# A change to a kernel

A Trainium2 kernel in raw Bass. Each change is traced through the code before it is run; then its result is given, and at the end why.

## The inputs

From the reference program:

~~~python
D_MODEL = 1024
BATCH = 1
SEQ = 1024
DEPTH = 1
DEC_BATCH = 8
DEC_SEQ = 1
PAST_LEN = 8192
PAGE_SIZE = 128
D_SC = D_MODEL
SC_CONV = 3
D_INNER = 2 * D_MODEL
SSM_HEADDIM = 64
SSM_HEADS = D_INNER // SSM_HEADDIM
SSM_GROUPS = 8
SSM_HPG = SSM_HEADS // SSM_GROUPS
SSM_STATE = 128
SSM_CONV = 4
SSM_CONV_DIM = D_INNER + 2 * SSM_GROUPS * SSM_STATE
SSM_CHUNK = 128
N_EXP_GROUPS = 4
EXP_PER_GROUP = 8
N_EXPERTS = N_EXP_GROUPS * EXP_PER_GROUP
TOP_K_INNER = 2
D_EXPERT = 512
MOE_BLOCK = 128
ALPHA = (2.0 * DEPTH) ** 0.25
BETA = (8.0 * DEPTH) ** -0.25
LN_EPS = 1e-5
RMS_EPS = 1e-5
IN_SIZES = (D_SC, D_SC, D_SC, D_INNER, SSM_CONV_DIM, SSM_HEADS, D_MODEL, D_MODEL)
IN_COLS = sum(IN_SIZES)
kernel_name = 'hybrid_shortconv_ssd_hmoe_step'
~~~

The reference program's inputs, by name, type and shape:

~~~text
x_prompt: float32 [1, 1024, 1024]
x_sample: float32 [8, 1, 1024]
state_ssm: float32 [1, 8, 32, 64, 128]
state_ssm_conv: float32 [1, 8, 3, 4096]
state_sc_conv: float32 [1, 8, 2, 1024]
c_prompt: float32 [1, 1024]
c_sample: float32 [8, 1024]
ln_in_g: float32 [1024]
ln_in_b: float32 [1024]
w_ada: float32 [1, 1024, 6144]
b_ada: float32 [1, 6144]
w_in: float32 [1, 1024, 11296]
conv_sc_w: float32 [1, 3, 1024]
w_sc_out: float32 [1, 1024, 1024]
conv_ssm_w: float32 [1, 4, 4096]
conv_ssm_b: float32 [1, 4096]
dt_bias: float32 [1, 32]
a_log: float32 [1, 32]
d_skip: float32 [1, 32]
ssm_norm_g: float32 [1, 2048]
w_ssm_out: float32 [1, 2048, 1024]
w_o: float32 [1, 1024, 1024]
ln_mix_g: float32 [1, 1024]
ln_mix_b: float32 [1, 1024]
w_route_g: float32 [1, 1024, 4]
b_route_g: float32 [1, 4]
w_route_e: float32 [1, 1024, 32]
b_route_e: float32 [1, 32]
w_moe_13: float32 [1, 32, 1024, 1024]
w_moe_2: float32 [1, 32, 512, 1024]
ln_ffn_g: float32 [1, 1024]
ln_ffn_b: float32 [1, 1024]
~~~

## The kernel

This version passes the check below. Parts that the changes do not touch are left out, as marked.

~~~python
from contextlib import ExitStack
import concourse.bass as bass
from concourse import mybir
F32 = mybir.dt.float32
F32R = mybir.dt.float32r
I32 = mybir.dt.int32
ALU = mybir.AluOpType
ACT = mybir.ActivationFunctionType
AX = mybir.AxisListType
ds = bass.ds
P = 128
D = 1024
KD = D // P
SEQ = 1024
NS = 8
TOK = SEQ + NS
TILES = SEQ // P
SUB = TOK // 3
D_INNER = 2 * D
GROUPS = 8
HEADS = 32
HPG = HEADS // GROUPS
HD = 64
N = 128
CHUNKS = SEQ // P
# ... lines 26 to 28 left out
ALPHA = 2.0 ** 0.25
# ... lines 30 to 37 left out
EXPERTS, EGROUPS, PER_GROUP, D_EXP = 32, 4, 8, 512
BLOCKS = 48
OVER = BLOCKS - EXPERTS
PAIRS = EXPERTS // 2
ROWS_S = 29
ROWS_C = 21
MODW = 6 * D
MROWS = NS + 1
class Steps:
    def __init__(self, eng, sem):
        self.eng, self.sem, self.n, self.turn, self.per = eng, sem, 0, None, 0
    def did(self, ins):
        ins.then_inc(self.sem, 1)
        self.n += 1
    def settle(self):
        if self.turn is None:
            self.eng.wait_ge(self.sem, self.n)
        else:
            self.eng.wait_ge(self.sem, self.turn * self.per + self.n)
    def enter(self, turn, per):
        self.turn, self.per, self.start = turn, per, self.n
    def leave(self, turns):
        assert self.n - self.start == self.per, f"steps per turn: {self.n - self.start}"
        self.n = self.start + turns * self.per
        self.turn = None
def widen(ap, axis, count):
    v = ap.unsqueeze(axis)
    shape = list(v.shape)
    shape[axis] = count
    return v.to_broadcast(shape)
def build(nc, t, o):
    (y_prompt, y_sample, p_ssm, p_ssm_conv, p_sc_conv, s_ssm, s_ssm_conv, s_sc_conv) = o
    ctx = ExitStack()
    with ctx:
        def sem(name):
            return ctx.enter_context(nc.semaphore(name))
        ARENA = 53200 - KD * TOK - 8
        one = ctx.enter_context(nc.sbuf_tensor("one", [P, 8], F32))
        with nc.sbuf_tensor("u_whole", [P, KD * TOK], F32) as whole:
            u_whole = whole
        u_lo_f = ctx.enter_context(nc.sbuf_tensor("u_lo", [P, KD * TOK], F32R))
        with nc.sbuf_tensor("arena", [P, ARENA], F32) as whole:
            arena = whole
# ... lines 81 to 83 left out
        S0 = W0 + 6 * KD * P
        V2 = S0 + KD * TOK
        P0 = V2 + KD * TOK
        P1 = W0 + 3 * D
        with ExitStack() as moe:
            x_parts = moe.enter_context(nc.sbuf_tensor("x_parts", [P, 6 * D], F32R))
            moe.enter_context(nc.sbuf_tensor("below_we_parts", [P, S0 - 6 * D], F32))
            we_parts = moe.enter_context(nc.sbuf_tensor("we_parts", [P, V2 - S0 + 4 * D], F32R))
        YH = KD * SUB
        with ExitStack() as out_b:
            out_b.enter_context(nc.sbuf_tensor("below_yb_left", [P, PR0], F32))
            yb_left = [out_b.enter_context(nc.sbuf_tensor(f"yb_left{x}", [P, YH], F32R)) for x in range(3)]
            out_b.enter_context(nc.sbuf_tensor("below_w_third", [P, D], F32))
            w_third = out_b.enter_context(nc.sbuf_tensor("w_third", [P, 2 * D], F32R))
            out_b.enter_context(nc.sbuf_tensor("below_yb_right", [P, V2 - W0 - 3 * D], F32))
            yb_right = [out_b.enter_context(nc.sbuf_tensor(f"yb_right{x}", [P, YH], F32R)) for x in range(3)]
        u_hi_f = ctx.enter_context(nc.sbuf_tensor("u_hi", [P, PR0], F32R))
        w_pairs = ctx.enter_context(nc.sbuf_tensor("w_pairs", [P, YST0 - PR0], F32R))
        ctx.enter_context(nc.sbuf_tensor("below_w_odd", [P, P1 - YST0], F32))
        w_odd = ctx.enter_context(nc.sbuf_tensor("w_odd", [P, 2 * D], F32R))
# ... lines 104 to 110 stand in the diff
        mod_dram = nc.dram_tensor("mod_dram", (MROWS, MODW), F32, kind="Internal").ap()
        cum_dram = nc.dram_tensor("cum_dram", (GROUPS * CHUNKS * HPG * P,), F32, kind="Internal").ap()
        u2_dram = nc.dram_tensor("u2_dram", (TOK, D), F32, kind="Internal").ap()
        yb_dram = nc.dram_tensor("yb_dram", (2 * GROUPS, P, TOK), F32, kind="Internal").ap()
        rows_dram = nc.dram_tensor("rows_dram", (2 * TOK, D), F32, kind="Internal").ap()
# ... lines 116 to 132 left out
        ident = keep.take(P)
        tri = keep.take(P)
        stri = keep.take(P)
        ones = keep.take(P)
        ones_avg = keep.take(P)
        epsc = keep.take(1)
# ... lines 139 to 145 left out
        cum_t = keep.take(GROUPS * CHUNKS * HPG)
        wend = keep.take(GROUPS * CHUNKS * HPG)
        decay = keep.take(GROUPS * CHUNKS * HPG)
        dta_g = keep.take(GROUPS * CHUNKS * HPG)
        dt_s = keep.take(16 * NS)
# ... lines 151 to 156 stand in the diff
        HS0 = S0 + 10 * TOK
        late = (YST0, HS0, HS0 + 2 * D)
        wada += [arena[:, late[x % 3]:late[x % 3] + 2 * D] for x in range(2 * KD)]
        CSC0, TAIL0 = HS0 + 4 * D + 512, K0 - 40 - 512
        r0 = Room(S0, S0 + 8 * TOK + SEQ // 2)
# ... lines 162 to 183 left out
        spread = arena[0:NS, D0 + 256:D0 + 256 + 512]
# ... lines 185 to 231 left out
        x1 = arena[:, PR0:X1_END].rearrange("p (i d) -> p i d", i=TILES + 1)
# ... lines 233 to 245 left out
        NI = TILES + 1
# ... lines 247 to 262 left out
        NBX = BLOCKS + 2
# ... lines 264 to 281 left out
        w_his = [we_parts[:, x:x + 2 * D] for x in w_at]
        w_los = [we_parts[:, x + 2 * D:x + 4 * D] for x in w_at]
        yo = u2
        g2_p, ffn_g, ffn_b = wflat[3:6]
        g2_s = arena[0:NS, K0 + 5 * P + 1:K0 + 5 * P + 1 + D]
        dest_i = r3.take(2 * NI).bitcast(I32)
        wts = r3.take(2 * NI)
        tok_of = r3.take(NBX).bitcast(I32)
        plan = r3.take(NBX + 1)[0:1].bitcast(I32)
        idx2 = r3.take(2).bitcast(I32)
        dst_of = r3.take(NBX).bitcast(I32)
        dst2 = r3.take(2).bitcast(I32)
        spare = r3.take(1)
# ... lines 295 to 306 stand in the diff
        mod_done, mod_added, mod_stored = sem("mod_done"), sem("mod_added"), sem("mod_stored")
        cols_turned, cols_copied = sem("cols_turned"), sem("cols_copied")
        var_ready, std_ready = sem("var_ready"), sem("std_ready")
        x0_ready = sem("x0_ready")
        stage_stored = sem("stage_stored")
        x0_stored = sem("x0_stored")
        x_turned, ut_ready, ut_s_ready = sem("x_turned"), sem("ut_ready"), sem("ut_s_ready")
# ... lines 314 to 320 stand in the diff
        proj_done, raw_ready, tails_done, tail_copied, tail_stored = (
            sem("proj_done"), sem("raw_ready"), sem("tails_done"), sem("tail_copied"), sem("tail_stored"))
# ... lines 323 to 332 left out
        act_ln, fin_step = sem("act_ln"), sem("fin_step")
# ... lines 334 to 346 left out
        rank_done, onehot_ready, slots_done, routed = sem("rank_done"), sem("onehot_ready"), sem("slots_done"), sem("routed")
        finw_landed = sem("finw_landed")
        wraw_landed = [sem(f"wraw_landed{j}") for j in range(6)]
        whi_ready, wlo_ready, wparts_used = sem("whi_ready"), sem("wlo_ready"), sem("wparts_used")
        xg_landed = [sem(f"xg_landed{i}") for i in range(2)]
        idx_ready = sem("idx_ready")
        xg_turned, xthi_ready, xt_ready = sem("xg_turned"), sem("xthi_ready"), sem("xt_ready")
        sig_ready, h_ready = sem("sig_ready"), sem("h_ready")
# ... lines 355 to 365 stand in the diff
        HALF = SEQ // 2
        STEPS = [(u, part) for u in range(4) for part in range(3)] + [(4, 0), (4, 1), (5, 0), (5, 1), (4, 2), (5, 2)]
# ... lines 368 to 382 left out
        w13_v = t["w_moe_13"][0].rearrange("e (k p) c -> p (e k) c", p=P)
# ... lines 384 to 388 left out
        def slot_no(n, j):
            return j if isinstance(n, int) and n == 0 else n * 6 + (j - 2)
        block = ctx.enter_context(nc.Block())
        @block.sync
        def _(sp):
            def load_x(i):
# ... lines 395 to 401 stand in the diff
                    sp.wait_ge(mod_done, q - (2 if q >= 11 else 3))
# ... lines 403 to 408 left out
            def load_unit(u, col):
                sp.dma_start(wslot[u], w_in_v[:, :, ds(col, P)]).then_inc(w_landed[u], 16)
# ... lines 411 to 425 left out
            for dst, src in small:
                sp.dma_start(dst, src).then_inc(small_landed, 16)
# ... lines 428 to 598 left out
            def load_w13(j, x, expert):
                sp.dma_start(wraw[j].rearrange("p (k c) -> p k c", k=2),
                             w13_v[:, ds(expert * KD + 2 * x, 2), :]).then_inc(wraw_landed[j], 16)
            def load_w2(x, expert):
                sp.dma_start(wraw[2 + x].rearrange("p (k c) -> p k c", k=2),
                             w2_v[:, ds(expert * 4 + 2 * x, 2), :]).then_inc(wraw_landed[2 + x], 16)
# ... lines 605 to 610 left out
            for x, j in enumerate((0, 1, 4, 5)):
                sp.wait_ge(wlo_ready, x + 1)
                load_w13(j, x, 1)
            sp.wait_ge(routed, 1)
            extra = sp.value_load(plan[:, NBX:NBX + 1], min_val=0, max_val=OVER // 2)
            def expert_of(n):
                return sp.value_load(plan[:, ds(n, 1)], min_val=0, max_val=EXPERTS - 1)
            def pair_turn(i):
                for b in range(2):
                    n = i * 2 + (b + 2)
                    before, expert = (n - 1, n) if isinstance(i, int) else (expert_of(n - 1), expert_of(n))
                    for j in range(6):
                        sp.wait_ge(wlo_ready, i * 12 + (6 * b + 5 + j))
                        if j in (2, 3):
                            load_w2(j - 2, before)
                        else:
                            load_w13(j, j if j < 2 else j - 2, expert)
            for i in range(PAIRS - 2):
                pair_turn(i)
            with sp.Fori(0, extra + 1) as i:
# ... lines 631 to 639 stand in the diff
                             (ffn_g, t["ln_ffn_g"][0].partition_broadcast(P)),
                             (ffn_b, t["ln_ffn_b"][0].partition_broadcast(P))):
                sp.dma_start(dst, src).then_inc(finw_landed, 16)
            def load_rows(i):
# ... lines 644 to 664 stand in the diff
        @block.gpsimd
        def _(pool):
            st = Steps(pool, pool_step)
            st.did(pool.memset(ones, 1.0))
# ... lines 669 to 681 left out
            for i in range(TILES + 1):
                pool.wait_ge(x0_ready, i + 1)
                rows = P if i < TILES else NS
                pool.dma_start(tile_rows(x0_dram, i), xr[i][0:rows, :]).then_inc(x0_stored, 16)
            def low(g, u):
                pool.wait_ge(unit_high, g * 6 + (u + 1))
                pool.tensor_tensor(pair_lo[u % 3], wslot[u], pair_hi[u % 3].bitcast(F32),
                                   ALU.subtract).then_inc(unit_split, 1)
# ... lines 690 to 743 left out
            def gather(b, column, skip):
                pool.indirect_dma_start(xg[b], None, u2_dram, bass.IndirectOffsetOnAxis(ap=column, axis=0),
                                        **skip).then_inc(xg_landed[b], 16)
            def scatter(b):
                pool.indirect_dma_start(rows_dram, bass.IndirectOffsetOnAxis(ap=dst2[:, b:b + 1], axis=0), yo[b], None,
                                        bounds_check=2 * TOK - 1, oob_is_err=False).then_inc(rows_stored[b], 16)
            def carry_wait(carries_before):
# ... lines 751 to 761 stand in the diff
                    scatter(1 - b)
            pool.wait_ge(routed, 1)
            extra = pool.value_load(plan[:, NBX:NBX + 1], min_val=0, max_val=OVER // 2)
            carry_wait(None)
            for b in range(2):
                gather(b, tok_of[:, b:b + 1], {})
            for b in range(2):
                expert_turn(b, b)
# ... lines 770 to 785 stand in the diff
            act.wait_ge(ct_turned, 1)
# ... lines 787 to 789 left out
            def std(i):
                rows = P if i < TILES else NS
                act.wait_ge(var_ready, i + 1)
                act.activation(mv[0:rows, i, 2:3], mv[0:rows, i, 1:2], ACT.Sqrt,
                               bias=epsc[0:rows, :]).then_inc(std_ready, 1)
            def u_left(i):
                act.wait_ge(cols_copied, 4)
                act.wait_ge(x_turned, i + 1)
                for k in range(4):
                    src = x_banks[i % 2][0][:, k * P:(k + 1) * P]
                    last = act.activation(uT[:, k, i * P:(i + 1) * P], src, ACT.Identity,
                                          bias=shift_t[:, k, NS:MROWS], scale=scale_t[:, k, NS:MROWS])
                last.then_inc(ut_ready, 1)
            def u_high(i):
# ... lines 804 to 806 left out
                act.activation(u_hi[:, :, at], uT[:, :, at], ACT.Copy).then_inc(u_hi_ready, 1)
            for i in range(TILES + 1):
                std(i)
            def high(g, u):
                act.wait_ge(w_landed[u], g * 16 + 16)
                act.activation(pair_hi[u % 3], wslot[u], ACT.Copy).then_inc(unit_high, 1)
# ... lines 813 to 835 left out
            def silu(g, u, half):
                at = slice(HALF, TOK) if half else slice(0, HALF)
                act.wait_ge(conv_done, g * 8 + (4 * half + u + 1))
                act.activation(proc[u][:, at], proc[u][:, at], ACT.Silu).then_inc(silu_done, 1)
# ... lines 840 to 995 left out
            def short(i, first):
                for h in range(2):
                    v = 3 * h
                    for part in range(3):
# ... lines 1000 to 1002 left out
                        act.activation(scb[h][:, part * SUB:(part + 1) * SUB],
                                       banks[3 * (v % 2) + part][:, 0:SUB], ACT.Copy).then_inc(sc_copied, 1)
                    for part in range(3):
# ... lines 1006 to 1008 left out
                        act.activation(sbb[h][:, part * SUB:(part + 1) * SUB],
                                       banks[3 * (v % 2) + part][:, 0:SUB], ACT.Copy).then_inc(sb_copied, 1)
                    act.wait_ge(tail2_done, i * 2 + (h + 1))
                    act.activation(tail_sc[:, ds((i * 2 + h) * P, P)], bank6[0:10, h * P:(h + 1) * P],
                                   ACT.Copy).then_inc(tail2_copied, 1)
# ... lines 1014 to 1019 left out
            for i in range(TILES + 1):
                rows = P if i < TILES else NS
                act.wait_ge(var_ready, TILES + 2 + i)
                act.activation(mv2[0:rows, i % 2, 2:3], mv2[0:rows, i % 2, 1:2], ACT.Sqrt,
                               bias=epsc[0:rows, :]).then_inc(std_ready, 1)
                act.wait_ge(u2_turned, i + 1)
                for half in range(2):
                    src = banks[4 + half].rearrange("p (k t) -> p k t", k=4)[:, :, 0:rows]
                    dst = u2t[i % 2][:, 512 * half:512 * half + 512].rearrange("p (k t) -> p k t", k=4)[:, :, 0:rows]
# ... lines 1029 to 1033 left out
            act.activation(grp_t, grp_d, ACT.Exp).then_inc(route_e, 1)
            act.wait_ge(route_d, 2)
# ... lines 1036 to 1049 stand in the diff
                act.wait_ge(xg_turned, n * 2 + (half + 1))
                act.activation(xt_hi[b][:, 512 * half:512 * half + 512], bank6, ACT.Copy).then_inc(xthi_ready, 1)
            def silu(b, n):
                act.wait_ge(wparts_used, n * 6 + 4)
                act.activation(hm[b], banks[2 * b][:, :], ACT.Silu).then_inc(sig_ready, 1)
            def h_high(b, n):
                act.wait_ge(ht_turned, n + 1)
                act.activation(ht_hi[b], bank7, ACT.Copy).then_inc(hthi_ready, 1)
            def out_rows(b, n, used, stored):
                act.wait_ge(wparts_used, used)
                if not (isinstance(stored, int) and stored == 0):
# ... lines 1061 to 1067 stand in the diff
                w_high(n, 3)
# ... lines 1069 to 1074 stand in the diff
                w_high(n + 1, 1)
            act.wait_ge(logits_done, 1)
            act.wait_ge(u2_stored[0], 80)
            act.wait_ge(u2_stored[1], 64)
            for j in range(3):
                w_high(0, j)
            act.wait_ge(routed, 1)
            extra = act.value_load(plan[:, NBX:NBX + 1], min_val=0, max_val=OVER // 2)
# ... lines 1083 to 1085 left out
            w_high(0, 3)
            x_high(1, 1, 1)
            w_high(1, 0)
            w_high(1, 1)
            expert_turn(1, 1, 0)
# ... lines 1091 to 1117 stand in the diff
                dve.bn_aggr(mv[0:rows, i, 0:2], stats[0:rows, i, :]).then_inc(var_ready, 1)
                dve.wait_ge(std_ready, i + 1)
                st.did(dve.reciprocal(mv[0:rows, i, 3:4], mv[0:rows, i, 2:3]))
                st.settle()
                dve.tensor_scalar(x, x, mv[0:rows, i, 0:1], mv[0:rows, i, 3:4], ALU.subtract,
# ... lines 1123 to 1131 left out
            src = bank6[:, 0:KD * (ROWS_C + 2)].rearrange("p (k r) -> p k r", k=KD)
# ... lines 1133 to 1143 left out
            for half in range(2):
                dve.wait_ge(cols_turned, 2 + half)
                src = banks[1 + half][:, 0:16 * ROWS_S].rearrange("p (k r) -> p k r", k=16)
# ... lines 1147 to 1238 left out
            dve.tensor_tensor(dta_g.rearrange("p (g c r) -> p g c r", **gcr),
                              dt_g.rearrange("p (g c r) -> p g c r", **gcr),
                              widen(alog.rearrange("p (g r) -> p g r", g=GROUPS), 2, CHUNKS),
                              ALU.mult).then_inc(dta_ready, 1)
            dve.tensor_tensor(das, dtr[0:NS, NP_:DTW], alog[0:NS, :], ALU.mult).then_inc(dta_ready, 1)
            dve.wait_ge(cum_done, 1)
            dve.tensor_copy(cum_rows, bank6[:, 0:256]).then_inc(cols_copied, 1)
            st.did(dve.tensor_copy(cum_t, bank7[:, 0:256]))
            st.did(dve.tensor_copy(cend, bank7[:, 256:512]))
            st.settle()
            dve.tensor_tensor(wend, cend, cum_t, ALU.subtract).then_inc(dt_sum, 1)
            dve.wait_ge(dt_exp, 2)
            spr = spread.rearrange("p (x b h) -> p x b h", x=2, b=NS)
# ... lines 1252 to 1261 stand in the diff
                    src = bank7[HD * h:HD * h + HD, 256 * x:256 * x + 256].rearrange("p (b j h) -> p h j b", b=NS, h=2)
                    last = dve.tensor_copy(dst[HD * h:HD * h + HD, :].rearrange("p (j b) -> p j b", b=NS), src[:, h])
                    if (x, h) != (1, 1):
                        st.did(last)
            last.then_inc(dt_ready, 1)
            dve.wait_ge(dt_ready, 1)
            add_mod(1)
            def conv(g, u, half):
                idx = (g * 2, g * 2 + 1, g + 16, g + 24)[u]
                src, dst = raw[u], proc[u]
# ... lines 1272 to 1275 left out
                end = TOK if half else HALF
# ... lines 1277 to 1569 left out
            def w_low(n, j):
                slot = (0, 1, 4, 5)[j] if isinstance(n, int) and n == 0 else j
                v = parts_of(n, j)
                dve.wait_ge(whi_ready, slot_no(n, j) + 1)
                dve.tensor_tensor(w_los[v], wraw[slot], w_his[v].bitcast(F32), ALU.subtract).then_inc(wlo_ready, 1)
# ... lines 1575 to 1663 left out
            dve.tensor_copy(tok_of[:, 2:NBX], tok_f[:, 2:NBX]).then_inc(routed, 1)
            dve.wait_ge(routed, 1)
            extra = dve.value_load(plan[:, NBX:NBX + 1], min_val=0, max_val=OVER // 2)
            def x_low(b, n, half):
                at = slice(512 * half, 512 * half + 512)
                dve.wait_ge(xthi_ready, n * 2 + (half + 1))
                dve.tensor_tensor(xt_lo[b][:, at], bank6, xt_hi[b][:, at].bitcast(F32),
                                  ALU.subtract).then_inc(xt_ready, 1)
            def h_both(b, n):
                dve.wait_ge(sig_ready, n + 1)
                dve.tensor_tensor(hm[b], hm[b], banks[2 * b + 1][:, :], ALU.mult).then_inc(h_ready, 1)
            def h_low(b, n):
                dve.wait_ge(hthi_ready, n + 1)
# ... lines 1677 to 1688 stand in the diff
                w_low(n + 1, 0)
                x_low(1 - b, n + 1, 1)
                w_low(n + 1, 1)
            next_rows(0, slice(2, 3))
            w_low(0, 2)
# ... lines 1694 to 1696 left out
            w_low(0, 3)
            x_low(1, 1, 1)
            w_low(1, 0)
            w_low(1, 1)
            expert_turn(1, 1, slice(3, 4), slice(0, 1))
# ... lines 1702 to 1751 stand in the diff
            pe.wait_ge(c_landed, 32)
            for k in range(KD):
                last = pe.transpose(bank6[:, k * MROWS:(k + 1) * MROWS], crow[:, k * P:(k + 1) * P],
                                    ident[0:MROWS, 0:MROWS])
# ... lines 1756 to 1909 left out
            for s in range(10, 18):
                turn(0, (s,))
                if s == 11:
                    pe.wait_ge(dta_ready, 1)
                    for x in range(2):
                        pe.matmul(bank6[:, x * P:(x + 1) * P], dta_g[:, x * P:(x + 1) * P], tri, start=True, stop=True)
# ... lines 1916 to 1923 stand in the diff
                    for x in range(2):
# ... lines 1925 to 1949 left out
            def merge(i, first, split_before, out_slots, src, gate_sem, gate_free, out_sem, out_free):
# ... lines 1951 to 2042 left out
            def turn_rows(b, n, half, landed):
                if half == 0:
                    pe.wait_ge(xg_landed[b], landed)
                if not (isinstance(n, int) and n == 0 and half == 0):
                    pe.wait_ge(xt_ready, n * 2 + half)
                for k in range(4):
                    kk = 4 * half + k
                    last = pe.transpose(bank6[:, k * P:(k + 1) * P], xg[b][:, kk * P:(kk + 1) * P], ident)
                last.then_inc(xg_turned, 1)
# ... lines 2052 to 2064 left out
            def down(b, n, x, v, parts_done):
                pe.wait_ge(wlo_ready, parts_done)
                for low in range(2):
                    if x == 0:
                        pe.wait_ge(htlo_ready if low else hthi_ready, n + 1)
                    for k in range(2):
                        kk = 2 * x + k
                        at = slice(kk * P, (kk + 1) * P)
                        for half in range(2):
                            out = banks[4 + half][:, :]
                            cols = slice(D * k + 512 * half, D * k + 512 * half + 512)
                            if low:
                                last = pe.matmul(out, ht_lo[b][:, at], w_his[v][:, cols], start=False,
                                                 stop=(kk == 3))
                            else:
                                pe.matmul(out, ht_hi[b][:, at], w_his[v][:, cols], start=(kk == 0), stop=False)
                                pe.matmul(out, ht_hi[b][:, at], w_los[v][:, cols], start=False, stop=False)
                return last
            def turn_h(b, n):
                pe.wait_ge(h_ready, n + 1)
                for k in range(4):
                    last = pe.transpose(bank7[:, k * P:(k + 1) * P], hm[b][:, k * P:(k + 1) * P], ident)
                last.then_inc(ht_turned, 1)
            def expert_turn(b, n, landed):
                first = isinstance(n, int) and n == 0
                pe.wait_ge(xt_ready, n * 2 + 2)
                if first:
                    gate_up(b, n, 0, 0).then_inc(wparts_used, 1)
                    gate_up(b, n, 1, 1).then_inc(wparts_used, 1)
                else:
                    if not (isinstance(n, int) and n == 1):
                        pe.wait_ge(h_ready, n - 1)
                    gate_up(b, n, 0, 0).then_inc(wparts_used, 1)
                    turn_h(1 - b, n - 1)
                    gate_up(b, n, 1, 1).then_inc(wparts_used, 1)
                    if not (isinstance(n, int) and n == 1):
                        pe.wait_ge(o_free, n * 2 - 2)
# ... lines 2102 to 2110 stand in the diff
            for half in range(2):
                turn_rows(0, 0, half, 16)
            expert_turn(0, 0, 16)
            expert_turn(1, 1, 32)
# ... lines 2115 to 2140 stand in the diff
        "d_skip", "ssm_norm_g", "w_ssm_out", "w_o", "ln_mix_g", "ln_mix_b", "w_route_g", "b_route_g", "w_route_e",
        "b_route_e", "w_moe_13", "w_moe_2", "ln_ffn_g", "ln_ffn_b"]
_OUTS = [(1, SEQ, D), (NS, 1, D), (1, 1, HEADS, HD, N), (1, 1, 3, CONV_DIM), (1, 1, 2, D), (1, NS, HEADS, HD, N),
# ... lines 2144 to 2154 left out
    for i, shape in enumerate(_OUTS):
# ... lines 2156 to 2159 left out
~~~

## The check

Each version is built for the chip and then run in the instruction-level simulator with its race detector on. The run must end, and the outputs must be finite and agree with the reference within bounds. A version can fail by a data race, a semaphore race, a deadlock, NaN or inf, wrong values, a read of memory that it has not written, or a refusal by the build. The simulator fills memory that was never written with NaN and refuses most reads of bytes that still belong to an earlier tile. The race detector takes semaphore waits and drains, with what follows from them, as order. Queue order serves between TensorE's matmuls and transposes, except in the row-tile case below; on another engine it does not order a compute instruction's write after an earlier compute instruction's read, whatever the distance. It also counts as data races, when nothing orders them, two engines on one PSUM bank and 32-partition quadrant, reads included; two matmuls from different row tiles of one tiling mode into one bank and quadrant; and two Pool instructions in which different Q7 cores both read or both write the same 16 partitions, the cores being counted from each operand's start partition. A wait on an engine's compute instruction covers its earlier compute instructions. Most reads of SBUF or PSUM bytes last written under another tensor's name are refused, padding included.

## Change 1, to the kernel above

~~~diff
--- before.py
+++ after.py
@@ -104,7 +104,8 @@
         ctx.enter_context(nc.sbuf_tensor("below_w_even", [P, P0 - P1 - 2 * D], F32))
         w_even = ctx.enter_context(nc.sbuf_tensor("w_even", [P, 2 * D], F32R))
         K0 = ARENA - 3312
-        banks = [ctx.enter_context(nc.psum_tensor(f"bank{i}", [P, 512], F32)) for i in range(6)]
+        wide = [ctx.enter_context(nc.psum_tensor(f"bank{2 * i}{2 * i + 1}", [P, 1024], F32)) for i in range(3)]
+        banks = [wide[i // 2][:, 512 * (i % 2):512 * (i % 2) + 512] for i in range(6)]
         pair = ctx.enter_context(nc.psum_tensor("bank67", [P, 1024], F32))
         bank6, bank7 = pair[:, 0:512], pair[:, 512:1024]
         x0_dram = nc.dram_tensor("x0_dram", (TOK, D), F32, kind="Internal").ap()
@@ -151,6 +152,7 @@
         dec_s = keep.take(16 * NS)
         stats2 = cum_t[:, 0:12]
         mv2 = cum_t[:, 16:24].rearrange("p (x a) -> p x a", x=2)
+        fst = cum_t[:, 24:24 + 4 * (TILES + 1)].rearrange("p (x a) -> p x a", a=4)
         XR0 = K0 - (TILES + 1) * D
         xr = [arena[:, XR0 + i * D:XR0 + (i + 1) * D] for i in range(TILES + 1)]
         wada = [arena[:, 2 * D * x:2 * D * (x + 1)] for x in range(7)] + [arena[:, YST0:YST0 + 2 * D]]
@@ -295,12 +297,13 @@
         r5 = Room(V2 + 4 * D, P0)
         w2_raw = [r5.take(2 * D) for _ in range(2)]
         wraw = [u_whole[:, 0:2 * D], *w2_raw] + [u_whole[:, 2 * D * x:2 * D * x + 2 * D] for x in range(1, 4)]
-        fa = [u_whole[:, x * D:(x + 1) * D] for x in range(3)]
-        fb = [u_whole[:, x * D:(x + 1) * D] for x in range(3, 6)]
-        spread_f = arena[:, V2 + 4 * D:V2 + 4 * D + 2 * NI * P].rearrange("p (a t) -> p a t", t=P)
+        fa = [u_whole[:, x * D:(x + 1) * D] for x in range(TILES)] + [arena[:, S0 + 8 * D:S0 + 9 * D]]
+        fb = [arena[:, S0 + x * D:S0 + (x + 1) * D] for x in range(TILES)] + [arena[:, S0 + 9 * D:S0 + 10 * D]]
+        spread_f = [arena[:, 2 * D * a:2 * D * a + D].rearrange("p (i t) -> p i t", t=P) for a in range(2)]
+        FIN_ORDER = [TILES] + list(range(TILES))
         c_landed, small_landed = sem("c_landed"), sem("small_landed")
         wada_landed = [sem(f"wada_landed{i}") for i in range(4)]
-        x_landed = [sem(f"x_landed{i}") for i in range(4)]
+        tile_landed = [sem(f"tile_landed{i}") for i in range(TILES + 1)]
         consts_ready = sem("consts_ready")
         pool_step, dve_step, act_step = sem("pool_step"), sem("dve_step"), sem("act_step")
         ct_turned, ct_ready = sem("ct_turned"), sem("ct_ready")
@@ -314,7 +317,7 @@
         dt_raw, dt_in, dt_exp, dt_sum, dt_ln, dta_ready = (sem("dt_raw"), sem("dt_in"), sem("dt_exp"), sem("dt_sum"),
                                                          sem("dt_ln"), sem("dta_ready"))
         cum_done, wend_ready = sem("cum_done"), sem("wend_ready")
-        spread_ready, spread_done, dt_ready = sem("spread_ready"), sem("spread_done"), sem("dt_ready")
+        dt_ready = sem("dt_ready")
         w_landed = [sem(f"w_landed{u}") for u in range(6)]
         unit_high, unit_split = sem("unit_high"), sem("unit_split")
         yb_landed = [sem(f"yb_landed{i}") for i in range(2)]
@@ -355,11 +358,11 @@
         ht_turned, hthi_ready, htlo_ready = sem("ht_turned"), sem("hthi_ready"), sem("htlo_ready")
         o_free = sem("o_free")
         rows_stored = [sem(f"rows_stored{i}") for i in range(2)]
-        fin_landed = [sem(f"fin_landed{i}") for i in range(3)]
+        z_ready, made_by_act = sem("z_ready"), sem("made_by_act")
         u_hi_ready, u_lo_ready, split_ready = sem("u_hi_ready"), sem("u_lo_ready"), sem("split_ready")
         f_summed, y_out, spread_f_ready = sem("f_summed"), sem("y_out"), sem("spread_f_ready")
         f_scaled = sem("f_scaled")
-        y_stored = [sem(f"y_stored{i}") for i in range(3)]
+        y_stored = sem("y_stored")
         carried = sem("carried")
         w_in_v = t["w_in"][0].rearrange("(k p) c -> p k c", p=P)
         w_ada_v = t["w_ada"][0].rearrange("(k p) c -> p k c", p=P)
@@ -395,7 +398,7 @@
                 if i >= 4:
                     sp.wait_ge(var_ready, i - 3)
                 src = t["x_prompt"][0, i * P:(i + 1) * P, :] if i < TILES else t["x_sample"].rearrange("b l d -> (b l) d")
-                sp.dma_start(xr[i][0:src.shape[0], :], src).then_inc(x_landed[i % 4], 16)
+                sp.dma_start(xr[i][0:src.shape[0], :], src).then_inc(tile_landed[i], 16)
             def load_wada(q):
                 third, k = q // KD, q % KD
                 if q >= 4:
@@ -631,9 +634,6 @@
                 pair_turn(i + (PAIRS - 2))
             expert = expert_of(extra * 2 + (2 * PAIRS - 1))
             for x in range(2):
-                sp.wait_ge(wlo_ready, extra * 12 + (12 * PAIRS - 7 + x))
-                sp.dma_start(wraw[x][:, 0:P], w13_v[:, 0, 0:P]).then_inc(wraw_landed[x], 16)
-            for x in range(2):
                 sp.wait_ge(wlo_ready, extra * 12 + (12 * PAIRS - 5 + x))
                 load_w2(x, expert)
             for dst, src in ((g2_p, mod_dram[NS, 5 * D:6 * D].partition_broadcast(P)), (g2_s, mod_dram[0:NS, 5 * D:6 * D]),
@@ -644,21 +644,17 @@
                 rows = P if i < TILES else NS
                 for a, buf in enumerate((fa, fb)):
                     at = a * TOK + i * P
-                    sp.dma_start(buf[i % 3][0:rows, :], rows_dram[at:at + rows, :]).then_inc(fin_landed[i % 3], 16)
+                    sp.dma_start(buf[i][0:rows, :], rows_dram[at:at + rows, :]).then_inc(tile_landed[i], 16)
             for b in range(2):
                 sp.wait_ge(rows_stored[b], extra * 16 + (16 * PAIRS))
-            for i in range(3):
+            for i in FIN_ORDER:
                 load_rows(i)
-            for i in range(TILES + 1):
-                sp.wait_ge(y_out, i + 1)
+            for m, i in enumerate(FIN_ORDER):
+                sp.wait_ge(y_out, m + 1)
                 rows = P if i < TILES else NS
                 dst = y_prompt[0, i * P:(i + 1) * P, :] if i < TILES else y_sample.rearrange("b l d -> (b l) d")
-                sp.dma_start(dst, fa[i % 3][0:rows, :]).then_inc(y_stored[i % 3], 16)
-                if i + 3 <= TILES:
-                    sp.wait_ge(y_stored[i % 3], 16 * (i // 3 + 1))
-                    load_rows(i + 3)
-            for i in range(3):
-                sp.wait_ge(y_stored[i], 48)
+                sp.dma_start(dst, fa[i][0:rows, :]).then_inc(y_stored, 16)
+            sp.wait_ge(y_stored, 16 * (TILES + 1))
             sp.wait_ge(tail_stored, 768)
             sp.wait_ge(pstate_stored, 128)
             sp.wait_ge(hs_stored, 256)
@@ -751,11 +747,12 @@
                 if carries_before is not None:
                     pool.wait_ge(carried, carries_before)
                 pool.tensor_tensor(spare, ones[:, 0:1], ones[:, 0:1], ALU.mult).then_inc(carried, 1)
-            def expert_turn(b, n):
-                pool.wait_ge(xg_turned, n * 2 + 2)
+            def expert_turn(b, n, more=True):
                 pool.wait_ge(idx_ready, n + 1)
-                carry_wait(1 if isinstance(n, int) and n == 0 else n * 2)
-                gather(b, idx2[:, b:b + 1], dict(bounds_check=TOK - 1, oob_is_err=False))
+                if more:
+                    pool.wait_ge(xg_turned, n * 2 + 2)
+                    carry_wait(1 if isinstance(n, int) and n == 0 else n * 2)
+                    gather(b, idx2[:, b:b + 1], dict(bounds_check=TOK - 1, oob_is_err=False))
                 if not (isinstance(n, int) and n == 0):
                     pool.wait_ge(o_free, n * 2)
                     carry_wait(n * 2 + 1)
@@ -770,16 +767,18 @@
             def pair_turn(i):
                 for b in range(2):
                     expert_turn(b, i * 2 + (b + 2))
-            for i in range(PAIRS - 2):
+            for i in range(PAIRS - 3):
                 pair_turn(i)
             with pool.Fori(0, extra + 1) as i:
-                pair_turn(i + (PAIRS - 2))
-            pool.wait_ge(idx_ready, extra * 2 + (2 * PAIRS + 1))
-            pool.wait_ge(o_free, extra * 4 + 4 * PAIRS)
-            carry_wait(extra * 4 + 4 * PAIRS)
-            scatter(1)
-            pool.wait_ge(xg_landed[0], extra * 16 + (16 * PAIRS + 16))
-            pool.wait_ge(xg_landed[1], extra * 16 + (16 * PAIRS + 16))
+                pair_turn(i + (PAIRS - 3))
+            expert_turn(0, extra * 2 + (2 * PAIRS - 2), False)
+            for b in range(2):
+                pool.wait_ge(idx_ready, extra * 2 + (2 * PAIRS + b))
+                pool.wait_ge(o_free, extra * 4 + (4 * PAIRS - 2 + 2 * b))
+                carry_wait(extra * 4 + (4 * PAIRS - 2 + b))
+                scatter(b)
+            pool.wait_ge(xg_landed[0], extra * 16 + 16 * PAIRS)
+            pool.wait_ge(xg_landed[1], extra * 16 + 16 * PAIRS)
         @block.scalar
         def _(act):
             st = Steps(act, act_step)
@@ -1036,14 +1035,12 @@
             act.activation(lt, ld, ACT.Exp).then_inc(route_e, 1)
             act.wait_ge(route_d, 3)
             act.activation(wb, wb, ACT.Exp).then_inc(route_e, 1)
-            def w_high(n, j, last=False):
+            def w_high(n, j):
                 g = slot_no(n, j)
                 first = isinstance(n, int) and n == 0
                 slot = (0, 1, 4, 5)[j] if first else j
                 act.wait_ge(wraw_landed[slot], n * 16 + (0 if slot in (2, 3) else 16))
-                if last:
-                    act.wait_ge(wlo_ready, g - 2)
-                elif not (first and j < 3):
+                if not (first and j < 3):
                     act.wait_ge(wparts_used, g - 2)
                 act.activation(w_his[parts_of(n, j)], wraw[slot], ACT.Copy).then_inc(whi_ready, 1)
             def x_high(b, n, half):
@@ -1061,7 +1058,7 @@
                     act.wait_ge(rows_stored[1 - b], stored)
                 act.activation(yo[b][:, 0:512], banks[4][:, :], ACT.Copy).then_inc(o_free, 1)
                 act.activation(yo[b][:, 512:1024], banks[5][:, :], ACT.Copy).then_inc(o_free, 1)
-            def expert_turn(b, n, stored):
+            def expert_turn(b, n, stored, more=True):
                 silu(1 - b, n - 1)
                 w_high(n, 2)
                 h_high(1 - b, n - 1)
@@ -1069,6 +1066,8 @@
                 w_high(n, 4)
                 w_high(n, 5)
                 out_rows(1 - b, n - 1, n * 6 + 2, stored)
+                if not more:
+                    return
                 x_high(1 - b, n + 1, 0)
                 w_high(n + 1, 0)
                 x_high(1 - b, n + 1, 1)
@@ -1091,27 +1090,47 @@
             def pair_turn(i):
                 expert_turn(0, i * 2 + 2, i * 16 + 16)
                 expert_turn(1, i * 2 + 3, i * 16 + 16)
-            for i in range(PAIRS - 2):
+            for i in range(PAIRS - 3):
                 pair_turn(i)
             with act.Fori(0, extra + 1) as i:
-                pair_turn(i + (PAIRS - 2))
-            silu(1, extra * 2 + (2 * PAIRS - 1))
-            w_high(extra * 2 + (2 * PAIRS), 2)
-            h_high(1, extra * 2 + (2 * PAIRS - 1))
-            w_high(extra * 2 + (2 * PAIRS), 3, True)
-            out_rows(1, extra * 2 + (2 * PAIRS - 1), extra * 12 + (12 * PAIRS), extra * 16 + (16 * PAIRS))
-            for i in range(TILES + 1):
+                pair_turn(i + (PAIRS - 3))
+            end = extra * 2 + (2 * PAIRS)
+            expert_turn(0, end - 2, extra * 16 + (16 * PAIRS - 16))
+            expert_turn(1, end - 1, extra * 16 + (16 * PAIRS - 16), False)
+            for x in range(2):
+                act.wait_ge(wraw_landed[2 + x], extra * 32 + 32 * PAIRS)
+                act.wait_ge(wparts_used, extra * 12 + (12 * PAIRS - 4 + x))
+                act.activation(w_his[1 + x], wraw[2 + x], ACT.Copy).then_inc(whi_ready, 1)
+            silu(1, end - 1)
+            h_high(1, end - 1)
+            act.wait_ge(wparts_used, extra * 12 + 12 * PAIRS)
+            act.wait_ge(rows_stored[1], extra * 16 + (16 * PAIRS - 16))
+            act.activation(yo[1][:, 0:512], banks[4], ACT.Copy).then_inc(o_free, 1)
+            s = fst[0:NS, TILES]
+            act.wait_ge(tile_landed[TILES], 48)
+            act.activation(fa[TILES][0:NS, :], fa[TILES][0:NS, :], ACT.Copy,
+                           scale=wts[0:NS, TILES:TILES + 1]).then_inc(made_by_act, 1)
+            for m, i in enumerate(FIN_ORDER):
                 rows = P if i < TILES else NS
-                act.wait_ge(var_ready, 2 * TILES + 3 + i)
-                act.activation(mv2[0:rows, i % 2, 2:3], mv2[0:rows, i % 2, 1:2], ACT.Sqrt,
-                               bias=epsc[0:rows, :]).then_inc(std_ready, 1)
+                z, drop, s = fa[i][0:rows, :], fb[i][0:rows, :], fst[0:rows, i]
+                act.wait_ge(z_ready, m + 1)
+                st.did(act.activation(s[:, 1:2], s[:, 0:1], ACT.Copy, scale=-1.0 / D))
+                st.settle()
+                st.did(act.activation(drop, z, ACT.Square, bias=s[:, 1:2], accum_out=s[:, 2:3]))
+                st.settle()
+                act.activation(s[:, 3:4], s[:, 2:3], ACT.Sqrt, bias=epsc[0:rows, :],
+                               scale=1.0 / D).then_inc(std_ready, 1)
+                act.wait_ge(var_ready, 2 * TILES + 3 + m)
+                st.did(act.activation(s[:, 1:2], s[:, 1:2], ACT.Copy, scale=s[:, 2:3]))
+                st.settle()
+                act.activation(z, z, ACT.Identity, bias=s[:, 1:2], scale=s[:, 2:3]).then_inc(made_by_act, 1)
         @block.vector
         def _(dve):
             st = Steps(dve, dve_step)
             def norm(i):
                 rows = P if i < TILES else NS
                 x = xr[i][0:rows, :]
-                dve.wait_ge(x_landed[i % 4], 16 * (i // 4 + 1))
+                dve.wait_ge(tile_landed[i], 16)
                 for h in range(2):
                     st.did(dve.bn_stats(stats[0:rows, i, 6 * h:6 * h + 6], x[:, 512 * h:512 * h + 512]))
                 st.settle()
@@ -1252,10 +1271,10 @@
             st.did(dve.tensor_tensor(spr[:, 0], widen(dtr[0:NS, NP_:DTW], 1, NS),
                                      widen(ident[0:NS, 0:NS], 2, HEADS), ALU.mult))
             dve.tensor_tensor(spr[:, 1], widen(das, 1, NS),
-                              widen(ident[0:NS, 0:NS], 2, HEADS), ALU.mult).then_inc(spread_ready, 1)
+                              widen(ident[0:NS, 0:NS], 2, HEADS), ALU.mult).then_inc(dta_ready, 1)
             dve.wait_ge(wend_ready, 1)
             st.did(dve.tensor_tensor(wend, wend, dt_g, ALU.mult))
-            dve.wait_ge(spread_done, 1)
+            dve.wait_ge(cum_done, 2)
             dve.wait_ge(wend_ready, 2)
             for x, dst in ((0, dt_s), (1, dec_s)):
                 for h in range(2):
@@ -1677,12 +1696,15 @@
                 dve.tensor_tensor(ht_lo[b], bank7, ht_hi[b].bitcast(F32), ALU.subtract).then_inc(htlo_ready, 1)
             def next_rows(b, column):
                 dve.tensor_copy(idx2[:, b:b + 1], tok_of[:, column]).then_inc(idx_ready, 1)
-            def expert_turn(b, n, column, done_column):
+            def expert_turn(b, n, column, done_column, more=True):
                 h_both(1 - b, n - 1)
                 w_low(n, 2)
                 h_low(1 - b, n - 1)
                 for j in range(3, 6):
                     w_low(n, j)
+                if not more:
+                    dve.tensor_copy(dst2[:, 1 - b:2 - b], dst_of[:, done_column]).then_inc(idx_ready, 1)
+                    return
                 dve.tensor_copy(dst2[:, 1 - b:2 - b], dst_of[:, done_column])
                 next_rows(b, column)
                 x_low(1 - b, n + 1, 0)
@@ -1702,50 +1724,70 @@
             def pair_turn(i):
                 expert_turn(0, i * 2 + 2, ds(i * 2 + 4, 1), ds(i * 2 + 1, 1))
                 expert_turn(1, i * 2 + 3, ds(i * 2 + 5, 1), ds(i * 2 + 2, 1))
-            for i in range(PAIRS - 2):
+            for i in range(PAIRS - 3):
                 pair_turn(i)
             with dve.Fori(0, extra + 1) as i:
-                pair_turn(i + (PAIRS - 2))
-            h_both(1, extra * 2 + (2 * PAIRS - 1))
-            dve.tensor_copy(dst2[:, 1:2], dst_of[:, ds(extra * 2 + (2 * PAIRS - 1), 1)]).then_inc(idx_ready, 1)
-            w_low(extra * 2 + (2 * PAIRS), 2)
-            h_low(1, extra * 2 + (2 * PAIRS - 1))
-            w_low(extra * 2 + (2 * PAIRS), 3)
-            dve.wait_ge(routed, 1)
-            dve.wait_ge(wlo_ready, extra * 12 + (12 * PAIRS + 2))
-            dve.tensor_tensor(spread_f, widen(ident, 1, 2 * NI), widen(wts, 2, P), ALU.mult).then_inc(spread_f_ready, 1)
+                pair_turn(i + (PAIRS - 3))
+            end = extra * 2 + (2 * PAIRS)
+            expert_turn(0, end - 2, ds(end, 1), ds(end - 3, 1))
+            expert_turn(1, end - 1, None, ds(end - 2, 1), False)
+            dve.tensor_copy(dst2[:, 1:2], dst_of[:, ds(end - 1, 1)]).then_inc(idx_ready, 1)
+            for a in range(2):
+                last = dve.tensor_tensor(spread_f[a], widen(ident, 1, TILES), widen(wts[:, a * NI:a * NI + TILES], 2, P),
+                                         ALU.mult)
+            last.then_inc(spread_f_ready, 1)
+            for x in range(2):
+                dve.wait_ge(whi_ready, extra * 12 + (12 * PAIRS - 1 + x))
+                dve.tensor_tensor(w_los[1 + x], wraw[2 + x], w_his[1 + x].bitcast(F32),
+                                  ALU.subtract).then_inc(wlo_ready, 1)
+            h_both(1, end - 1)
+            h_low(1, end - 1)
+            fin = Steps(dve, fin_step)
             dve.wait_ge(finw_landed, 128)
-            fin = Steps(dve, fin_step)
             for row in (g2_p, g2_s):
                 fin.did(dve.tensor_scalar(row, row, 1.0, None, ALU.add))
-            for i in range(TILES + 1):
+            dve.wait_ge(wparts_used, extra * 12 + 12 * PAIRS)
+            dve.wait_ge(rows_stored[1], extra * 16 + (16 * PAIRS - 16))
+            dve.tensor_copy(yo[1][:, 512:1024], banks[5]).then_inc(o_free, 1)
+            def add_rows(m):
+                i = FIN_ORDER[m]
+                rows, z, s = (P if i < TILES else NS), fa[i], fst[:, i]
+                z = z[0:rows, :]
+                if i == TILES:
+                    dve.wait_ge(made_by_act, 1)
+                    fin.did(dve.scalar_tensor_tensor(z, fb[i][0:rows, :], wts[0:rows, NI + i:NI + i + 1], z, ALU.mult,
+                                                     ALU.add))
+                    fin.settle()
+                    fin.did(dve.tensor_tensor(z, z, g2_s, ALU.mult))
+                    fin.settle()
+                else:
+                    dve.wait_ge(f_summed, i + 1)
+                    dve.tensor_tensor(z, wide[i % 2][:, :], g2_p, ALU.mult).then_inc(f_scaled, 1)
+                    dve.wait_ge(f_scaled, i + 1)
+                dve.scalar_tensor_tensor(z, x1[0:rows, i, :], ALPHA, z, ALU.mult, ALU.add,
+                                         accum_out=s[0:rows, 0:1]).then_inc(z_ready, 1)
+            def finish(m):
+                i = FIN_ORDER[m]
                 rows = P if i < TILES else NS
-                g2 = g2_p if i < TILES else g2_s
-                x = fa[i % 3][0:rows, :]
-                dve.wait_ge(f_summed, i + 1)
-                if i == 0:
-                    fin.settle()
-                for half in range(2):
-                    at = slice(512 * half, 512 * half + 512)
-                    last = dve.tensor_tensor(x[:, at], banks[2 * (i % 2) + half][0:rows, :], g2[:, at], ALU.mult)
-                    if half == 0:
-                        fin.did(last)
-                last.then_inc(f_scaled, 1)
-                dve.wait_ge(f_scaled, i + 1)
-                fin.did(dve.scalar_tensor_tensor(x, x1[0:rows, i, :], ALPHA, x, ALU.mult, ALU.add))
+                z = fa[i][0:rows, :]
+                dve.wait_ge(made_by_act, m + 2)
+                fin.did(dve.tensor_tensor(z, z, ffn_g[0:rows, :], ALU.mult))
                 fin.settle()
-                for half in range(2):
-                    fin.did(dve.bn_stats(stats2[0:rows, 6 * half:6 * half + 6], x[:, 512 * half:512 * half + 512]))
-                fin.settle()
-                dve.bn_aggr(mv2[0:rows, i % 2, 0:2], stats2[0:rows, :]).then_inc(var_ready, 1)
-                dve.wait_ge(var_ready, 2 * TILES + 3 + i)
-                fin.did(dve.scalar_tensor_tensor(x, x, mv2[0:rows, i % 2, 0:1], ffn_g[0:rows, :], ALU.subtract,
-                                                 ALU.mult))
-                dve.wait_ge(std_ready, 2 * TILES + 3 + i)
-                fin.did(dve.reciprocal(mv2[0:rows, i % 2, 3:4], mv2[0:rows, i % 2, 2:3]))
-                fin.settle()
-                dve.scalar_tensor_tensor(x, x, mv2[0:rows, i % 2, 3:4], ffn_b[0:rows, :], ALU.mult,
-                                         ALU.add).then_inc(y_out, 1)
+                dve.tensor_tensor(z, z, ffn_b[0:rows, :], ALU.add).then_inc(y_out, 1)
+            def inverse(m):
+                i = FIN_ORDER[m]
+                rows = P if i < TILES else NS
+                s = fst[0:rows, i]
+                dve.wait_ge(std_ready, 2 * TILES + 3 + m)
+                dve.reciprocal(s[:, 2:3], s[:, 3:4]).then_inc(var_ready, 1)
+            add_rows(0)
+            for m in range(TILES + 1):
+                if m:
+                    finish(m - 1)
+                inverse(m)
+                if m < TILES:
+                    add_rows(m + 1)
+            finish(TILES)
         @block.tensor
         def _(pe):
             pe.wait_ge(consts_ready, 1)
@@ -1916,8 +1958,8 @@
                     pe.matmul(bank7[:, 0:256], tri, dta_g, start=True, stop=True)
                     pe.matmul(bank7[:, 256:512], ones, dta_g, start=True, stop=True).then_inc(cum_done, 1)
                 if s == 13:
-                    pe.wait_ge(spread_ready, 1)
-                    pe.matmul(bank7, ones[0:NS, :], spread, start=True, stop=True).then_inc(spread_done, 1)
+                    pe.wait_ge(dta_ready, 3)
+                    pe.matmul(bank7, ones[0:NS, :], spread, start=True, stop=True).then_inc(cum_done, 1)
                     mod_piece(15)
                 else:
                     q = 2 * s - 11 - (s > 13)
@@ -2102,9 +2144,11 @@
                     down(1 - b, n - 1, 0, 0, n * 6 + 1).then_inc(wparts_used, 1)
                     down(1 - b, n - 1, 1, 1, n * 6 + 2).then_inc(wparts_used, 1)
                 skip = 0 if first else 2
-                turn_rows(1 - b, n + 1, 0, landed)
+                if landed is not None:
+                    turn_rows(1 - b, n + 1, 0, landed)
                 gate_up(b, n, 2, 2 + skip).then_inc(wparts_used, 1)
-                turn_rows(1 - b, n + 1, 1, landed)
+                if landed is not None:
+                    turn_rows(1 - b, n + 1, 1, landed)
                 gate_up(b, n, 3, 3 + skip).then_inc(wparts_used, 1)
             pe.wait_ge(routed, 1)
             extra = pe.value_load(plan[:, NBX:NBX + 1], min_val=0, max_val=OVER // 2)
@@ -2115,26 +2159,27 @@
             def pair_turn(i):
                 expert_turn(0, i * 2 + 2, i * 16 + 32)
                 expert_turn(1, i * 2 + 3, i * 16 + 48)
-            for i in range(PAIRS - 2):
+            for i in range(PAIRS - 3):
                 pair_turn(i)
             with pe.Fori(0, extra + 1) as i:
-                pair_turn(i + (PAIRS - 2))
-            turn_h(1, extra * 2 + (2 * PAIRS - 1))
+                pair_turn(i + (PAIRS - 3))
+            end = extra * 2 + (2 * PAIRS)
+            expert_turn(0, end - 2, extra * 16 + 16 * PAIRS)
+            expert_turn(1, end - 1, None)
+            turn_h(1, end - 1)
             pe.wait_ge(o_free, extra * 4 + (4 * PAIRS - 2))
-            down(1, extra * 2 + (2 * PAIRS - 1), 0, 0, extra * 12 + (12 * PAIRS + 1)).then_inc(wparts_used, 1)
-            down(1, extra * 2 + (2 * PAIRS - 1), 1, 1, extra * 12 + (12 * PAIRS + 2)).then_inc(wparts_used, 1)
+            for x in range(2):
+                down(1, end - 1, x, 1 + x, extra * 12 + (12 * PAIRS - 1 + x)).then_inc(wparts_used, 1)
             pe.wait_ge(spread_f_ready, 1)
-            pe.wait_ge(h_ready, extra * 2 + (2 * PAIRS))
-            for i in range(TILES + 1):
-                rows = P if i < TILES else NS
-                pe.wait_ge(fin_landed[i % 3], 32 * (i // 3 + 1))
+            pe.wait_ge(h_ready, end)
+            for i in range(TILES):
+                pe.wait_ge(tile_landed[i], 48)
                 if i >= 2:
                     pe.wait_ge(f_scaled, i - 1)
                 for half in range(2):
                     for a, rows_of in enumerate((fa, fb)):
-                        last = pe.matmul(banks[2 * (i % 2) + half][0:rows, :], spread_f[0:rows, a * NI + i, 0:rows],
-                                         rows_of[i % 3][0:rows, 512 * half:512 * half + 512],
-                                         start=(a == 0), stop=(a == 1))
+                        last = pe.matmul(banks[2 * (i % 2) + half], spread_f[a][:, i, :],
+                                         rows_of[i][:, 512 * half:512 * half + 512], start=(a == 0), stop=(a == 1))
                 last.then_inc(f_summed, 1)
 _INS = ["x_prompt", "x_sample", "state_ssm", "state_ssm_conv", "state_sc_conv", "c_prompt", "c_sample", "ln_in_g",
         "ln_in_b", "w_ada", "b_ada", "w_in", "conv_sc_w", "w_sc_out", "conv_ssm_w", "conv_ssm_b", "dt_bias", "a_log",
~~~

### Trace

1. Hunks in order.
 - PSUM banks 0–5 become three [P,1024] tensors, with `banks` as slices.
 - `fst` takes `cum_t` columns 24:60.
 - `fa`, `fb` and `spread_f` move, and `FIN_ORDER` is new.
 - `x_landed` and `fin_landed` merge into nine `tile_landed`. `spread_ready` and `spread_done` fold into `dta_ready` and `cum_done`. `z_ready` and `made_by_act` appear, and `y_stored` becomes one semaphore.
 - SP drops two dummy weight loads and loads all final rows at once.
 - Pool gets `more=True`, a loop one pair shorter, and a new tail using `carried`.
 - ACT, DVE and PE get the same shorter loop, peeled turns, a tail on weight parts 1 and 2, and a new final normalisation.
 - The early norm and `spread` waits are renamed.

2. PSUM. `banks[0]` and `banks[1]` are the halves of `wide[0]`, and `banks[2]` and `banks[3]` of `wide[1]`. Each matmul still writes 512 fp32, one bank. DVE reads `wide[i % 2][:, :]` after `f_summed` reaches i+1. PE overwrites the pair at tile i+2 only after `f_scaled` i+1. This closes on `pe.wait_ge(f_scaled, i - 1)`.

3. Renamed early semaphores. `dta_ready` gets three increments, all from DVE, and PE waits 3 before the spread matmul. `cum_done` gets 1 at s=11 and 2 at s=13, both from PE. DVE waits 1 and then 2. The third `dta_ready` increment comes after DVE's wait for `cum_done` 1, so neither count can be met by a wrong increment. The semaphore totals: +5 for tile_landed against x_landed, −2, −3+2 and −2, net 0.

4. `tile_landed[i]`: 16 from the x tile, then two row loads bring it to 48. PE for tiles 0 to 7 and ACT for tile 8 wait 48, the full sum; the Trainium skill's DMA page warns that a lower count can pass early when two DMAs in flight share a semaphore. The only wait for 16 is in `norm`, long before the row loads. Closed.

5. Trip counts. Let end = 2·extra + 2·PAIRS = 32 + 2·extra. With PAIRS = 16, the static loops cover i = 0..12 and the Fori covers i = 13..13+extra. Pair i handles n = 2i+2 and 2i+3, so the last looped n is 2·(13+extra)+3 = end−3. The peeled turns are end−2 and end−1. SP keeps its own range and loads parts up to n = end−1.

6. Weight counts. `w_low(end-1, 2)` makes `wlo_ready` 6·end−5, and j=5 makes it 6·end−2. SP's final w2 loads wait 6·end−5+x, which is reached. The tail waits `wraw_landed[2 + x]` at 16·end, the total of that slot's loads. `wparts_used` reaches 6n+2 at the second `down` and 6n+3 at the third `gate_up`. For n=end−1 that is 6·end−4 and 6·end−3, exactly ACT's waits before parts 1 and 2. PE and DVE wait 6·end−1+x. Closed by arithmetic.

7. Gathers. Turn n gathers expert n+2, so the last looped turn, end−3, gathers end−1. PE's peeled turn end−2 waits `xg_landed[1]` at 16·extra+256 = 8·end, and experts 1, 3, …, end−1 give 8·end. Closed. DVE turn end−2 copies `tok_of` column end, at most 48, below NBX = 50.

8. Pool's `carried`: does the count hold once the gather is skipped? The helper is `pool.wait_ge(carried, carries_before)` followed by a tiny multiply `.then_inc(carried, 1)`.
 - `carry_wait(None)`: count 1.
 - Turn 0: waits 1, count 2; there is no scatter.
 - Turn 1: waits 2, count 3; waits 3, count 4.
 - Turn 2: waits 4, count 5; waits 5, count 6.
 - After turn n the count is 2n+2. A middle trip, n=13, waits 26 and 27 and leaves 28.
 - After turn end−3 the count is 2·end−4. With extra = 0, n=29 leaves 60.

9. The new call is `expert_turn(0, extra * 2 + (2 * PAIRS - 2), False)`, with n = end−2. With `more` false, `carry_wait(... n * 2)` and its increment are skipped along with `gather`. The scatter part still runs `carry_wait(n * 2 + 1)`, which waits 2·end−3. For extra = 0, n=30 waits 61 while the count is 60. The increment that could make it 61 is the multiply behind this very wait, on the same queue.

10. Could another increment of `carried` help? The printed increments are only in `carry_wait`. The replaced tail waited extra·4+4·PAIRS = 2·end after turn end−1, whose formula also gives 2·(end−1)+2 = 2·end. That confirms the count as Pool's own, with no spare increment seen. The new tail waits 2·end−2+b, which again assumes the skipped increment happened. The error does not depend on extra.

11. What the stall reaches. Pool never issues `scatter(1)` for expert end−3, so `rows_stored[1]` stops at 8·end−32. ACT's turn end−1 calls `out_rows(0, end-2, ...)`, which waits `rows_stored[1 - b]` = `rows_stored[1]` for 16·extra+240 = 8·end−16. It is never met. SP's wait for 8·end on `rows_stored` also stands for ever. None of these waiters feeds `carried`.

12. `out_rows` waits on the other buffer's semaphore; are its counts otherwise right? At turn end−2 it waits `rows_stored[0]` at 8·end−16, and experts 0, 2, …, end−4 give that. Turn end−2 passes; only the missing scatter stops turn end−1.

13. Remaining places.
 - `fa[0..7]` cover `u_whole`, shared with `wraw`. Their loads follow both `rows_stored` totals, hence all weight use.
 - `fb` and `fa[8]` lie in the first 10·D columns from S0, inside the weight parts. They are written and read under arena's name, after the same waits.
 - `spread_f` lies over the x parts. Their layout is left out, so which half it overlays is not judged. DVE gets there after `w_low(end-1, 5)`, which follows the use of expert end−2's rows.
 - The final chain of `z_ready`, `std_ready`, `var_ready` and `made_by_act` alternates ACT and DVE with m+1, 2·TILES+3+m and m+2. The extra first `made_by_act` is tile 8's scaling. DVE's inverse(m) precedes add_rows(m+1), so no cycle appears.
 - The settles between ACT's statistic writes and their use as bias or scale cover the stale-operand hazard that the Trainium skill's VectorE page reports, ScalarE's accumulator case included.

14. Weighing. No certain build refusal or earlier race shows in the printed lines. The skipped `carried` increment is certain on every schedule and every routing: Pool waits for 2·end−3 with 2·end−4 present, before the last three scatters. The forecast is a hang in the expert tail, before any final output row is stored.

Verdict before the run: it deadlocks (chance of passing: 3 in 100).

### Result

The version deadlocked.

~~~text
DeadlockException: Deadlock detected!
simulate(): machine quiescent with 17 timeline(s) still parked — deadlock:
  Core 0: PL waits for an instruction of its own.
  The program has branches, so an instruction said to be still to come may never run.
  Core 0: PL is stuck at I-1995 (TensorTensor, kernel.py:749): carried (Sem255) is 60 and must be >= 61. PL I-1995 (TensorTensor, kernel.py:749) would add 1, but PL is stuck at it; 2 more instructions would add to it.
  Core 0: ACT is st
~~~

## Trying a fix

Steps 8 to 10 found it: `carried` (Sem255) is 60 and must be 61, because `more=False` skips one increment while `carry_wait(n * 2 + 1)` and both tail waits still count it. The skipped gather and the reordered tail also lose two orders: `dst2[:, 1:2]` and the last two scatters.

~~~diff
--- before.py
+++ after.py
@@ -756,5 +756,5 @@
                 if not (isinstance(n, int) and n == 0):
                     pool.wait_ge(o_free, n * 2)
-                    carry_wait(n * 2 + 1)
+                    carry_wait(n * 2 + 1 if more else n * 2)
                     scatter(1 - b)
             pool.wait_ge(routed, 1)
@@ -776,5 +776,7 @@
                 pool.wait_ge(idx_ready, extra * 2 + (2 * PAIRS + b))
                 pool.wait_ge(o_free, extra * 4 + (4 * PAIRS - 2 + 2 * b))
-                carry_wait(extra * 4 + (4 * PAIRS - 2 + b))
+                if b == 1:
+                    pool.wait_ge(rows_stored[0], extra * 16 + 16 * PAIRS)
+                carry_wait(extra * 4 + (4 * PAIRS - 3 + b))
                 scatter(b)
             pool.wait_ge(xg_landed[0], extra * 16 + 16 * PAIRS)
@@ -1732,5 +1734,4 @@
             expert_turn(0, end - 2, ds(end, 1), ds(end - 3, 1))
             expert_turn(1, end - 1, None, ds(end - 2, 1), False)
-            dve.tensor_copy(dst2[:, 1:2], dst_of[:, ds(end - 1, 1)]).then_inc(idx_ready, 1)
             for a in range(2):
                 last = dve.tensor_tensor(spread_f[a], widen(ident, 1, TILES), widen(wts[:, a * NI:a * NI + TILES], 2, P),
@@ -1742,4 +1743,5 @@
                                   ALU.subtract).then_inc(wlo_ready, 1)
             h_both(1, end - 1)
+            dve.tensor_copy(dst2[:, 1:2], dst_of[:, ds(end - 1, 1)]).then_inc(idx_ready, 1)
             h_low(1, end - 1)
             fin = Steps(dve, fin_step)
~~~

The last three carries now wait 2·end−4, 2·end−3 and 2·end−2, each already reached. Behind `h_both`, the `dst2` copy follows ACT's wait for the scatter of expert end−3. The last scatter follows the one before it, as in the replaced tail; its count 8·end is that buffer's total, so no cycle appears. The new final normalisation and the left-out layouts have not yet run and remain the main risk. Chance of passing: 66 in 100.

The patched version passed the check.

The run confirms that the chain of `carried` closes. The patch cures it and keeps the shortened gathers and the new tail; it was not run on a chip. No run tested the `dst2` move or the `rows_stored[0]` wait alone. That wait orders more than the deadlock needs. Whether the last two scatters can write the same rows rests on left-out lines. The order it restores was lost in the tails of ACT and DVE, which wait on `rows_stored[1]` where ACT's replaced tail waited on `rows_stored[0]`, and not by the skipped gather.

## Why change 1 failed

The rule that decides is the code's own count: a wait on a chained semaphore may count only adds that can run before it. Before the change every Pool turn after turn 0 ran both carries, so 2n and 2n+1 held throughout. A chip would hang as well: the Trainium skill's hang page names an unsatisfiable semaphore wait as a cause.

The second fault, which no run showed, has its own rule: a rewrite of `dst2[:, 1:2]` has to follow the scatter that reads it. Before the change `h_both(1, ...)` stood in front of the copy and brought that order through ACT's `out_rows`.

The trace in hindsight. The forecast was right. Steps 8 and 9 decided it, and their counts hold. Step 13 left the placement of `spread_f` over the x parts to left-out lines.

The trace missed a second fault, which no run showed alone: DVE's tail copy into `dst2[:, 1:2]` for expert end−1 follows turn end−1 directly, with nothing printed ordering it after expert end−3's scatter reads that column. The patched version puts the copy behind `h_both(1, end - 1)`, reached after ACT's wait on `rows_stored[1]` for that scatter.

To carry over. When a peeled turn skips an operation whose helper also increments a chained semaphore, recount every later wait on that chain, and check that descriptor columns rewritten in the new tail still follow the scatter that reads them.
